# A change to a kernel

A Trainium2 kernel in Tile for eight cores. Each change is traced through the code before it is run; then its result is given, and at the end why.

## The inputs

From the reference program:

~~~python
D_MODEL = 1024
BATCH = 1
SEQ = 1024
DEPTH = 1
PLE_DIM = 256
N_DIFF_HEADS = 8
DIFF_HEAD_DIM = 64
DIFF_V_DIM = 2 * DIFF_HEAD_DIM
N_RET_HEADS = 4
RET_KEY_DIM = 128
RET_VAL_DIM = 2 * RET_KEY_DIM
D_FF = 4 * D_MODEL
Q_BLOCK = 128
RET_CHUNK = 128
EPS = 1e-6
DIFF_QK_W = N_DIFF_HEADS * 2 * DIFF_HEAD_DIM
DIFF_V_W = N_DIFF_HEADS * DIFF_V_DIM
RET_QK_W = N_RET_HEADS * RET_KEY_DIM
RET_V_W = N_RET_HEADS * RET_VAL_DIM
IN_SPLITS = (DIFF_QK_W, DIFF_QK_W, DIFF_V_W,
             RET_QK_W, RET_QK_W, RET_V_W, RET_V_W,
             D_MODEL, D_MODEL)
D_IN = sum(IN_SPLITS)
kernel_name = "hybrid_diffattn_retention_gated_block"
_drawn_inputs = setup_float32
def setup_float32(seed: int = 0) -> dict:
    key = jax.random.key(0)
    ks = jax.random.split(key, 24)
    f32 = jnp.float32
    nrm = lambda k, shape, s: (jax.random.normal(k, shape, f32) * s)
    gain = lambda k, shape: 1.0 + 0.02 * jax.random.normal(k, shape, f32)
    L = DEPTH
    return {
        "x": nrm(ks[0], (BATCH, SEQ, D_MODEL), 1.0),
        "p": nrm(ks[1], (DEPTH, BATCH, SEQ, PLE_DIM), 1.0),
        "g_mix": gain(ks[2], (L, D_MODEL)),
        "w_in": nrm(ks[3], (L, D_MODEL, D_IN), D_MODEL ** -0.5),
        "lam_q1": nrm(ks[4], (L, DIFF_HEAD_DIM), 0.1),
        "lam_k1": nrm(ks[5], (L, DIFF_HEAD_DIM), 0.1),
        "lam_q2": nrm(ks[6], (L, DIFF_HEAD_DIM), 0.1),
        "lam_k2": nrm(ks[7], (L, DIFF_HEAD_DIM), 0.1),
        "g_diff_sub": gain(ks[8], (L, DIFF_V_DIM)),
        "g_ret_sub": gain(ks[9], (L, N_RET_HEADS, RET_VAL_DIM)),
        "w_branch_diff": nrm(ks[10], (L, DIFF_V_W, D_MODEL), DIFF_V_W ** -0.5),
        "w_branch_ret": nrm(ks[11], (L, RET_V_W, D_MODEL), RET_V_W ** -0.5),
        "w_out": nrm(ks[12], (L, D_MODEL, D_MODEL), D_MODEL ** -0.5),
        "g_mlp": gain(ks[13], (L, D_MODEL)),
        "w_ff1": nrm(ks[14], (L, D_MODEL, D_FF), D_MODEL ** -0.5),
        "w_ff2": nrm(ks[15], (L, D_FF, D_MODEL), D_FF ** -0.5),
        "g_ple": gain(ks[16], (L, D_MODEL)),
        "w_ple_gate": nrm(ks[17], (L, D_MODEL, D_MODEL), D_MODEL ** -0.5),
        "w_ple": nrm(ks[18], (L, PLE_DIM, D_MODEL), PLE_DIM ** -0.5),
        "g_final": gain(ks[19], (D_MODEL,)),
    }
def setup_float32(seed=0):
    import zlib
    import numpy as np
    out = dict(_drawn_inputs(seed))
    spreads = {}
    factors = {'g_mix': 2.93,
     'lam_k1': 4.391,
     'lam_q2': 4.605,
     'g_diff_sub': 178.721,
     'g_ret_sub': 75.953,
     'g_mlp': 10.022,
     'g_ple': 200.0,
     'g_final': 22.994,
     'p': 8.0,
     'w_ple_gate': 8.0,
     'w_ple': 8.0}
    for name, (base, spread) in spreads.items():
        noise = np.random.default_rng([zlib.crc32(name.encode()), seed]).standard_normal(out[name].shape)
        drawn = base * np.exp(spread * noise) if base else spread * noise
        out[name] = __import__('jax').numpy.asarray(drawn.astype(out[name].dtype))
    for name, factor in factors.items():
        out[name] = (out[name] * factor).astype(out[name].dtype)
    return out
def setup_inputs():
    return {k: jnp.asarray(v).astype(jnp.bfloat16) for k, v in setup_float32(0).items()}
~~~

## The kernel

This version passes the check below. Lines that stand in the diff are not repeated here, as marked.

~~~python
import numpy as np
from contextlib import ExitStack
import concourse.bass as bass
import concourse.tile as tile
from concourse import mybir
F32 = mybir.dt.float32
F16 = mybir.dt.float16
BF16 = mybir.dt.bfloat16
ACT = mybir.ActivationFunctionType
ALU = mybir.AluOpType
GROUPS = [list(range(8))]
EPS = 1e-6
P = 128
NT = 8
def input_shard_spec():
    return {}
def _tables():
    f = np.float64
    ident = np.eye(P, dtype=np.float16)
    q = np.arange(P)[:, None].astype(f)
    u = np.arange(1024)[None, :].astype(f)
    bias = np.zeros((8, P, 1024), np.float16)
    for h in range(8):
        slope = 2.0 ** (-(h + 1))
        dist = q + 896 - u
# ... lines 26 to 38 stand in the diff
    out = outs[0]
    ident_np, bias_np, dm_np, cst_np = _tables()
    ident_d = nc.inline_tensor(ident_np, name="ident_tab")
    bias_d = nc.inline_tensor(bias_np, name="bias_tab")
    dm_d = nc.inline_tensor(dm_np, name="dm_tab")
    cst_d = nc.inline_tensor(cst_np, name="cst_tab")
    pid = nc.sync.partition_id()
    w_in = ins["w_in"]
# ... lines 47 to 59 stand in the diff
            r = []
            for j in range(src.shape[1] // 512):
                t = slot([P, NT, 512])
# ... lines 63 to 91 stand in the diff
        for t in range(4, 8):
            load_x(t)
        w_sec(wq[:, :, 256:384], pid * 128 + 2048)
        biasT = attn.tile([P, 1024], F16, name="biasT")
        nc.sync.dma_start(out=biasT[:], in_=bias_d[bass.ds(pid, 1), :, :].rearrange("o p f -> p (o f)"))
        lamt = const.tile([P, 4, 64], BF16, name="lamt")
        for j, n in enumerate(("lam_q1", "lam_k1", "lam_q2", "lam_k2")):
            nc.sync.dma_start(out=lamt[:, j, :], in_=ins[n][0, :].partition_broadcast(P))
# ... lines 100 to 112 stand in the diff
        nc.sync.dma_start(out=gcol[:, 0:1], in_=ins["g_diff_sub"][0, :].rearrange("(p o) -> p o", o=1))
        nc.sync.dma_start(
            out=gcol[:, 1:2],
# ... lines 116 to 158 stand in the diff
        kT = attn.tile([P, 1024], F16, name="kT")
# ... lines 160 to 184 stand in the diff
            ps = projT(wq, 1, c)
            nc.scalar.copy(kT[:, cs], ps[:])
            ps = mm.tile([P, 4, P], F32, name="ps", tag="mm")
            for t in range(4):
                for k in range(NT):
# ... lines 190 to 203 stand in the diff
            n = (i + 1) * P
            l2 = small.tile([P, 2], F32, name="l2")
            pexp = []
            for c in range(2):
                sc = big.tile([P, 1024], F32, name="sc", tag="big")
                for n0 in range(0, n, 512):
                    n1 = min(n, n0 + 512)
                    nc.tensor.matmul(sc[:, n0:n1], qz[:, c, i * P:(i + 1) * P], kT[:, n0:n1], start=True, stop=True)
                mx = small.tile([P, 1], F32, name="mx")
                nc.vector.tensor_tensor_reduce(
                    out=sc[:, :n], in0=sc[:, :n], in1=biasT[:, 1024 - n:], scale=-1.0, scalar=3.0e38,
                    op0=ALU.add, op1=ALU.min, accum_out=mx[:])
                pe = attn.tile([P, 1024], F16, name="pe", tag="pe", bufs=4)
                nc.scalar.activation(pe[:, :n], sc[:, :n], ACT.Exp, scale=-1.0, bias=mx[:], accum_out=l2[:, c:c + 1])
                pexp.append(pe)
            return pexp, l2
        def att_out(i, pexp, l2):
            n = (i + 1) * P
            rec = small.tile([P, 2], F32, name="rec")
            nc.vector.reciprocal(rec[:], l2[:])
            p0, p1 = pexp
            nc.vector.tensor_scalar(p0[:, :n], p0[:, :n], rec[:, 0:1], None, ALU.mult)
            nc.vector.tensor_scalar(p1[:, :n], p1[:, :n], rec[:, 1:2], neglam[:], ALU.mult, ALU.mult)
            nc.vector.tensor_tensor(p0[:, :n], p0[:, :n], p1[:, :n], ALU.add)
            aT = attn.tile([P, NT, P], F16, name="aT", tag="aT", bufs=2)
            pa = at.tile([P, NT, P], F16, name="pa", tag="at")
            for k in range(i + 1):
                nc.tensor.transpose(pa[:, k, :], p0[:, k * P:(k + 1) * P], ident[:])
            nc.scalar.copy(aT[:, 0:i + 1, :], pa[:, 0:i + 1, :])
# ... lines 233 to 413 stand in the diff
~~~

## The check

Each version is built for the chip and then run in the instruction-level simulator with its race detector on. The run must end, and the outputs must be finite and agree with the reference within bounds. A version can fail by a data race, a semaphore race, a deadlock, NaN or inf, wrong values, a read of memory that it has not written, or a refusal by the build. The simulator fills memory that was never written with NaN and refuses most reads of bytes that still belong to an earlier tile. Tile gives a tile its slot at its first write; tiles of one tag take their slots in the order in which the code first writes them, while other ready work may be reordered; a deadlock over slots is found when the kernel is built. The race detector takes semaphore waits and drains, with what follows from them, as order. Queue order serves between TensorE's matmuls and transposes, except in the row-tile case below; on another engine it does not order a compute instruction's write after an earlier compute instruction's read, whatever the distance. It also counts as data races, when nothing orders them, two engines on one PSUM bank and 32-partition quadrant, reads included; two matmuls from different row tiles of one tiling mode into one bank and quadrant; and two Pool instructions in which different Q7 cores both read or both write the same 16 partitions, the cores being counted from each operand's start partition. A wait on an engine's compute instruction covers its earlier compute instructions. Most reads of SBUF or PSUM bytes last written under another tensor's name are refused, padding included.

## Change 1, to the kernel above

~~~diff
--- before.py
+++ after.py
@@ -26,13 +26,14 @@
         bias[h] = np.where(dist >= 0, -slope * dist, -60000.0).astype(np.float16)
     m = np.arange(P).astype(f)
     dm = np.zeros((8, P, P), np.float16)
-    cst = np.zeros((8, P, 4), np.float32)
+    cst = np.zeros((8, P, 12), np.float32)
     for c in range(8):
         g = np.log(1.0 - 2.0 ** (-5.0 - (c // 2)))
         dm[c] = np.where(m[None, :] >= m[:, None], np.exp(-g * (m[:, None] + 1)), 0.0)
         cst[c, :, 0] = np.exp(g * (P - 1 - m))
         cst[c, :, 1] = np.exp(g * (m + 1))
         cst[c, :, 2] = np.exp(g * P)
+        cst[c, :, 4 + 2 * (c // 2):6 + 2 * (c // 2)] = 1.0
     return ident, bias, dm, cst
 def kernel(tc, ins, outs):
     nc = tc.nc
@@ -47,13 +48,13 @@
     with ExitStack() as st:
         const = st.enter_context(tc.sbuf_pool(name="const", bufs=1))
         ring = st.enter_context(tc.sbuf_pool(name="ring", bufs=13))
-        work = st.enter_context(tc.sbuf_pool(name="work", bufs=2))
         small = st.enter_context(tc.sbuf_pool(name="small", bufs=4))
         attn_stack = ExitStack()
         attn = attn_stack.enter_context(tc.sbuf_pool(name="attn", bufs=1))
-        big = st.enter_context(tc.psum_pool(name="big", bufs=2))
-        mm = st.enter_context(tc.psum_pool(name="mm", bufs=2))
-        at = st.enter_context(tc.psum_pool(name="at", bufs=2))
+        ps_stack = ExitStack()
+        big = ps_stack.enter_context(tc.psum_pool(name="big", bufs=2))
+        mm = ps_stack.enter_context(tc.psum_pool(name="mm", bufs=2))
+        at = ps_stack.enter_context(tc.psum_pool(name="at", bufs=2))
         def slot(shape, dt=BF16):
             return ring.tile(shape, dt, name="w", tag="w")
         def load_cols(src):
@@ -63,29 +64,24 @@
                 nc.sync.dma_start(out=t[:], in_=src[:, j * 512:(j + 1) * 512].rearrange("(k p) c -> p k c", p=P))
                 r.append(t)
             return r
-        def load_rows(src):
-            r = []
-            for j in range(src.shape[0] // 512):
-                t = slot([P, 4, 1024])
-                nc.sync.dma_start(out=t[:], in_=src[j * 512:(j + 1) * 512, :].rearrange("(k p) c -> p k c", p=P))
-                r.append(t)
-            return r
         def w_sec(dst, off):
             nc.sync.dma_start(
                 out=dst, in_=w_in[0, :, bass.ds(off, P)].rearrange("(k p) c -> p k c", p=P)
             )
         head = pid // 2
-        odd = pid % 2
         ident = const.tile([P, P], F16, name="ident")
-        gmix = attn.tile([P, 1024], BF16, name="gmix")
         xs = [slot([P, 4, 1024]) for _ in range(2)]
         def load_x(t):
             nc.sync.dma_start(out=xs[t // 4][:, t % 4, :], in_=ins["x"][0, t * P:(t + 1) * P, :])
         load_x(0)
+        load_x(1)
+        grow = const.tile([32, P], BF16, name="grow")
         nc.sync.dma_start(out=ident[:], in_=ident_d[:, :])
-        nc.sync.dma_start(out=gmix[:], in_=ins["g_mix"][0, :].partition_broadcast(P))
-        for t in range(1, 4):
-            load_x(t)
+        for j, n in enumerate(("g_mix", "g_mlp", "g_ple", "g_final")):
+            src = ins[n][:] if n == "g_final" else ins[n][0, :]
+            nc.sync.dma_start(out=grow[j * 8:(j + 1) * 8, :], in_=src.rearrange("(k p) -> k p", p=P))
+        load_x(2)
+        load_x(3)
         wq = slot([P, NT, 384])
         w_sec(wq[:, :, 0:128], pid * 128)
         w_sec(wq[:, :, 128:256], pid * 128 + 1024)
@@ -100,13 +96,12 @@
         wr = slot([P, NT, 256])
         w_sec(wr[:, :, 0:128], head * 128 + 3072)
         w_sec(wr[:, :, 128:256], head * 128 + 3584)
-        wv = slot([P, NT, 384])
+        wv = slot([P, NT, 256])
         w_sec(wv[:, :, 0:128], pid * 128 + 4096)
-        w_sec(wv[:, :, 128:256], head * 256 + odd * (-128) + 4224)
-        w_sec(wv[:, :, 256:384], pid * 128 + 5120)
+        w_sec(wv[:, :, 128:256], pid * 128 + 5120)
         dmT = attn.tile([P, P], F16, name="dmT")
         nc.sync.dma_start(out=dmT[:], in_=dm_d[bass.ds(pid, 1), :, :].rearrange("o p f -> p (o f)"))
-        cst = const.tile([P, 4], F32, name="cst")
+        cst = const.tile([P, 12], F32, name="cst")
         nc.sync.dma_start(out=cst[:], in_=cst_d[bass.ds(pid, 1), :, :].rearrange("o p f -> p (o f)"))
         kdec, qdec, cdec = cst[:, 0:1], cst[:, 1:2], cst[:, 2:3]
         gcol = const.tile([P, 2], BF16, name="gcol")
@@ -116,43 +111,51 @@
             in_=ins["g_ret_sub"].rearrange("l h v -> (l h v)")[bass.ds(pid * 128, 128)].rearrange("(p o) -> p o", o=1),
         )
         hT = [ring.tile([P, NT, 512], F16, name="hT", tag="hT", bufs=2) for _ in range(2)]
-        xown = const.tile([P, 1024], BF16, name="xown")
+        xown = attn.tile([P, 1024], BF16, name="xown")
         nc.sync.dma_start(out=xown[:], in_=ins["x"][0, bass.ds(pid * 128, 128), :])
-        pown = const.tile([P, 256], BF16, name="pown")
+        pown = attn.tile([P, 256], BF16, name="pown")
         nc.sync.dma_start(out=pown[:], in_=ins["p"][0, 0, bass.ds(pid * 128, 128), :])
         wga = load_cols(w_in[0, :, 6144:7168])
         wgr = load_cols(w_in[0, :, 7168:8192])
-        wpl = const.tile([P, 2, 1024], BF16, name="wpl")
+        wpl = attn.tile([P, 2, 1024], BF16, name="wpl")
         nc.sync.dma_start(out=wpl[:], in_=ins["w_ple"][0, :, :].rearrange("(k p) c -> p k c", p=P))
         wbr = load_cols(ins["w_branch_ret"][0, :, :])
         wbd = load_cols(ins["w_branch_diff"][0, :, :])
-        gbc = {}
-        for n in ("g_mlp", "g_ple", "g_final"):
-            gbc[n] = const.tile([P, 1024], BF16, name=n)
-            src = ins[n][:] if n == "g_final" else ins[n][0, :]
-            nc.sync.dma_start(out=gbc[n][:], in_=src.partition_broadcast(P))
         wo = load_cols(ins["w_out"][0, :, :])
         wf1 = load_cols(ins["w_ff1"][0, :, :])
-        wf2 = load_rows(ins["w_ff2"][0, :, :])
+        wf2 = {}
+        for b, fh in ((0, 0), (1, 0), (0, 1), (1, 1), (2, 0), (2, 1), (3, 0), (3, 1)):
+            t = wf2[b, fh] = slot([P, 16, 256])
+            nc.sync.dma_start(out=t[:], in_=ins["w_ff2"][0, fh * 2048:(fh + 1) * 2048, b * 256:(b + 1) * 256]
+                              .rearrange("(k p) c -> p k c", p=P))
         wpg = load_cols(ins["w_ple_gate"][0, :, :])
-        mhalf = const.tile([P, 1], F32, name="mhalf")
+        mhalf = const.tile([P, P], F32, name="mhalf")
         nc.vector.memset(mhalf[:], -0.5)
+        ones = const.tile([P, P], BF16, name="ones")
+        nc.vector.memset(ones[:], 1.0)
+        identb = const.tile([P, P], BF16, name="identb")
+        nc.vector.tensor_copy(identb[:], ident[:])
         gc32 = const.tile([P, 2], F32, name="gc32")
         lprod = const.tile([P, 2, 64], F32, name="lprod")
         lsum = const.tile([P, 2], F32, name="lsum")
         lexp = const.tile([P, 2], F32, name="lexp")
         neglam = const.tile([P, 1], F32, name="neglam")
+        gT = const.tile([P, 4, NT], F32, name="gT")
+        pg = at.tile([P, 32], BF16, name="pg", tag="at")
+        nc.tensor.transpose(pg[:], grow[:], identb[0:32, 0:32])
+        nc.vector.tensor_copy(gT[:], pg[:].rearrange("p (j k) -> p j k", k=NT))
+        G_MLP, G_PLE = 1.0 / 16, 1.0 / 256
+        nc.vector.tensor_scalar(gT[:, 1, :], gT[:, 1, :], G_MLP, None, ALU.mult)
+        nc.vector.tensor_scalar(gT[:, 2, :], gT[:, 2, :], G_PLE, None, ALU.mult)
+        nc.vector.tensor_scalar(gT[:, 3, :], gT[:, 3, :], G_PLE, None, ALU.mult)
+        def rstd_to(r, ss, n, scale=1.0):
+            s2 = scale * scale
+            nc.vector.tensor_scalar(r, ss, s2 / n, EPS * s2, ALU.mult, ALU.add)
+            nc.gpsimd.tensor_tensor(r, r, mhalf[:, 0:r.shape[1]], ALU.pow)
         def rstd_of(ss, n, name):
             r = small.tile([P, 1], F32, name=name)
-            nc.vector.tensor_scalar(r[:], ss, 1.0 / n, EPS, ALU.mult, ALU.add)
-            nc.gpsimd.tensor_tensor(r[:], r[:], mhalf[:], ALU.pow)
+            rstd_to(r[:], ss, n)
             return r
-        def transpose8(dst, src):
-            pt = at.tile([P, NT, P], F16, name="pt", tag="at")
-            for k in range(NT):
-                nc.tensor.transpose(pt[:, k, :], src[:, k * P:(k + 1) * P], ident[:])
-            nc.scalar.copy(dst[:, 0:4], pt[:, 0:4])
-            nc.vector.tensor_copy(dst[:, 4:8], pt[:, 4:8])
         qz = attn.tile([P, 2, 1024], F16, name="qz")
         nc.gpsimd.memset(qz[64:128, 0, :], 0.0)
         nc.gpsimd.memset(qz[0:64, 1, :], 0.0)
@@ -160,25 +163,39 @@
         vv = attn.tile([P, NT, P], F16, name="vv")
         qrT = attn.tile([P, 1024], F16, name="qrT")
         krT = attn.tile([P, 1024], F16, name="krT")
-        vr = attn.tile([P, NT, 256], F16, name="vr")
+        vr = attn.tile([P, NT, P], F16, name="vr")
         sil = attn.tile([P, NT, P], F16, name="sil")
+        def normed(xt):
+            sq = attn.tile([P, 1024], BF16, name="sq", tag="sq", bufs=1)
+            ss = small.tile([P, 1], F32, name="ss")
+            nc.scalar.activation(sq[:], xt, ACT.Square, accum_out=ss[:])
+            r = rstd_of(ss[:], 1024, "r")
+            h = attn.tile([P, 1024], F16, name="h", tag="h", bufs=4)
+            nc.vector.tensor_scalar(h[:], xt, r[:], None, ALU.mult)
+            return h
+        def start(c):
+            hs = [normed(xs[c][:, t, :]) for t in range(4)]
+            for k2 in range(4):
+                pool, tag = ((mm, "mm"), (at, "at"))[k2 % 2]
+                pt = pool.tile([P, 2, 512], F16, name="pt", tag=tag)
+                for k in range(2):
+                    for t in range(4):
+                        nc.tensor.transpose(pt[:, k, t * P:(t + 1) * P],
+                                            hs[t][:, (k2 * 2 + k) * P:(k2 * 2 + k + 1) * P], ident[:])
+                for k in range(2):
+                    kk = k2 * 2 + k
+                    if k2 % 2 == 0:
+                        nc.vector.tensor_scalar(hT[c][:, kk, :], pt[:, k, :], gT[:, 0, kk:kk + 1], None, ALU.mult)
+                    else:
+                        nc.scalar.activation(hT[c][:, kk, :], pt[:, k, :], ACT.Copy, scale=gT[:, 0, kk:kk + 1])
         def projT(w, j, c):
             ps = mm.tile([P, 512], F32, name="ps", tag="mm")
             for k in range(NT):
                 nc.tensor.matmul(ps[:], w[:, k, j * P:(j + 1) * P], hT[c][:, k, :],
                                  start=(k == 0), stop=(k == NT - 1))
             return ps
-        for c in range(2):
+        def proj_attn(c):
             cs = slice(c * 512, (c + 1) * 512)
-            for t in range(c * 4, c * 4 + 4):
-                xt = xs[c][:, t % 4, :]
-                sq = work.tile([P, 1024], BF16, name="sq", tag="sq", bufs=1)
-                ss = small.tile([P, 1], F32, name="ss")
-                nc.scalar.activation(sq[:], xt, ACT.Square, accum_out=ss[:])
-                r = rstd_of(ss[:], 1024, "r")
-                h = work.tile([P, 1024], F16, name="h", tag="h")
-                nc.vector.scalar_tensor_tensor(h[:], xt, r[:], gmix[:], ALU.mult, ALU.mult)
-                transpose8(hT[c][:, :, (t % 4) * P:(t % 4 + 1) * P], h)
             ps = projT(wq, 0, c)
             nc.scalar.activation(qz[0:64, 0, cs], ps[0:64, :], ACT.Copy, scale=0.125)
             nc.vector.tensor_scalar(qz[64:128, 1, cs], ps[64:128, :], 0.125, None, ALU.mult)
@@ -190,14 +207,6 @@
                     nc.tensor.matmul(ps[:, t, :], hT[c][:, k, t * P:(t + 1) * P], wq[:, k, 256:384],
                                      start=(k == 0), stop=(k == NT - 1))
             nc.vector.tensor_copy(vv[:, c * 4:c * 4 + 4, :], ps[:])
-        hown = const.tile([P, NT, P], F16, name="hown")
-        nc.vector.tensor_scalar(gc32[:, 0:1], gcol[:, 0:1], 0.8, None, ALU.mult)
-        nc.vector.tensor_copy(gc32[:, 1:2], gcol[:, 1:2])
-        for j in range(2):
-            nc.vector.tensor_tensor(lprod[:, j, :], lamt[:, 2 * j, :], lamt[:, 2 * j + 1, :], ALU.mult)
-        nc.vector.reduce_sum(lsum[:], lprod[:], axis=mybir.AxisListType.X)
-        nc.scalar.activation(lexp[:], lsum[:], ACT.Exp)
-        nc.vector.scalar_tensor_tensor(neglam[:], lexp[:, 1:2], -0.2, lexp[:, 0:1], ALU.add, ALU.subtract)
         yaT = attn.tile([P, NT, P], F16, name="yaT")
         yaA = const.tile([P, NT, P], F16, name="yaA")
         def att_scores(i):
@@ -233,181 +242,281 @@
             po = at.tile([P, P], F32, name="po", tag="at")
             for k in range(i + 1):
                 nc.tensor.matmul(po[:], aT[:, k, :], vv[:, k, :], start=(k == 0), stop=(k == i))
-            sq2 = attn.tile([P, 256], F32, name="sq2", tag="sq2", bufs=2)
+            sq2 = attn.tile([P, P], F32, name="sq2", tag="sq2", bufs=2)
             ss = small.tile([P, 1], F32, name="ss")
-            nc.scalar.activation(sq2[:, 0:128], po[:], ACT.Square, accum_out=ss[:])
+            nc.scalar.activation(sq2[:], po[:], ACT.Square, accum_out=ss[:])
             r = rstd_of(ss[:], 128, "r")
             y16 = attn.tile([P, P], F16, name="y16", tag="y16", bufs=2)
             nc.vector.tensor_scalar(y16[:], po[:], r[:], None, ALU.mult)
             pt = at.tile([P, P], F16, name="pt2", tag="at")
             nc.tensor.transpose(pt[:], y16[:], ident[:])
             nc.scalar.activation(yaT[:, i, :], pt[:], ACT.Copy, scale=gc32[:, 0:1])
-        prev = None
-        for i in range(NT):
-            cur = att_scores(i)
-            if prev is not None:
-                att_out(i - 1, *prev)
-            prev = cur
-        att_out(NT - 1, *prev)
+        pend = []
+        def attention(i):
+            if i < NT:
+                pend.append((i, *att_scores(i)))
+            if i == NT or len(pend) > 1:
+                att_out(*pend.pop(0))
+        yrT = attn.tile([P, NT, P], F16, name="yrT")
+        yrA = const.tile([P, NT, P], F16, name="yrA")
+        R = attn.tile([P, P], F32, name="R")
+        R16 = attn.tile([P, NT, P], F16, name="R16")
+        pos = attn.tile([P, NT, P], F32, name="pos")
+        ssr = attn.tile([P, NT], F32, name="ssr")
+        def proj_ret(c):
+            cs = slice(c * 512, (c + 1) * 512)
+            ps = projT(wr, 0, c)
+            nc.scalar.copy(qrT[:, cs], ps[:])
+            ps = projT(wr, 1, c)
+            nc.scalar.activation(krT[:, cs], ps[:], ACT.Copy, scale=float(128 ** -0.5))
+            for t in range(0, 4, 2):
+                ps = mm.tile([P, 2, 256], F32, name="ps", tag="mm")
+                for j in range(2):
+                    for k in range(NT):
+                        nc.tensor.matmul(ps[:, j, :], hT[c][:, k, (t + j) * P:(t + j + 1) * P], wv[:, k, :],
+                                         start=(k == 0), stop=(k == NT - 1))
+                g = c * 4 + t
+                nc.scalar.copy(vr[:, g:g + 2, :], ps[:, :, 0:128])
+                th = attn.tile([P, 2, P], F32, name="th", tag="th", bufs=2)
+                nc.scalar.activation(th[:], ps[:, :, 128:256], ACT.Tanh, scale=0.5)
+                nc.vector.scalar_tensor_tensor(sil[:, g:g + 2, :], th[:], 1.0, ps[:, :, 128:256], ALU.add, ALU.mult)
+        def retention(c):
+            ps = mm.tile([P, 4, P], F32, name="ps", tag="mm")
+            pk = mm.tile([P, 4, P], F16, name="pk", tag="mm")
+            for j in range(4):
+                cs = slice((c * 4 + j) * P, (c * 4 + j + 1) * P)
+                nc.tensor.matmul(ps[:, j, :], krT[:, cs], qrT[:, cs], start=True, stop=True)
+            for j in range(4):
+                cs = slice((c * 4 + j) * P, (c * 4 + j + 1) * P)
+                nc.tensor.transpose(pk[:, j, :], krT[:, cs], ident[:])
+            s16 = attn.tile([P, 4, P], F16, name="s16", tag="s16", bufs=2)
+            nc.vector.tensor_tensor(s16[:], ps[:], dmT[:].unsqueeze(1).broadcast_to([P, 4, P]), ALU.mult)
+            kd = attn.tile([P, 4, P], F16, name="kd", tag="kd", bufs=2)
+            nc.scalar.activation(kd[:], pk[:], ACT.Copy, scale=kdec)
+            pr = mm.tile([P, 4, P], F32, name="pr", tag="mm")
+            for j in range(4):
+                nc.tensor.matmul(pr[:, j, :], kd[:, j, :], vr[:, c * 4 + j, :], start=True, stop=True)
+            for j in range(4):
+                i = c * 4 + j
+                if i == NT - 1:
+                    break
+                if i == 0:
+                    nc.vector.tensor_copy(R[:], pr[:, 0, :])
+                else:
+                    nc.vector.scalar_tensor_tensor(R[:], R[:], cdec, pr[:, j, :], ALU.mult, ALU.add)
+                nc.gpsimd.tensor_copy(R16[:, i + 1, :], R[:])
+            po = mm.tile([P, 4, P], F32, name="po", tag="mm")
+            for j in range(4):
+                i = c * 4 + j
+                cs = slice(i * P, (i + 1) * P)
+                nc.tensor.matmul(po[:, j, :], s16[:, j, :], vr[:, i, :], start=True, stop=(i == 0))
+                if i > 0:
+                    nc.tensor.matmul(po[:, j, :], qrT[:, cs], R16[:, i, :], start=False, stop=True)
+            nc.scalar.activation(pos[:, c * 4:c * 4 + 4, :], po[:], ACT.Copy, scale=qdec)
+            for j in range(4):
+                i = c * 4 + j
+                sq2 = attn.tile([P, P], F32, name="sq2", tag="sq2", bufs=2)
+                nc.scalar.activation(sq2[:], pos[:, i, :], ACT.Square, accum_out=ssr[:, i:i + 1])
+        def ret_out():
+            ssA = attn.tile([P, 8, NT], F32, name="ssA")
+            with tc.collective(replica_groups=GROUPS, shared_outs=[ssA[:]], sems=1) as cc:
+                (recv,) = cc.sems
+                inc = cc.remote_dma_broadcast_einops(ssA[:], ssr[:], remote_sem=recv, repeat="R p f -> S p R f")
+                cc.wait_inc(recv, inc, acquire=[ssA[:]])
+            ssM = attn.tile([P, NT, 8], F32, name="ssM")
+            nc.vector.tensor_tensor(ssM[:], ssA[:].rearrange("p r f -> p f r"),
+                                    cst[:, 4:12].unsqueeze(1).broadcast_to([P, NT, 8]), ALU.mult)
+            rr = attn.tile([P, NT], F32, name="rr")
+            nc.vector.reduce_sum(rr[:], ssM[:], axis=mybir.AxisListType.X)
+            rstd_to(rr[:], rr[:], 256)
+            y8 = attn.tile([P, NT, P], F16, name="y8", tag="h", bufs=4)
+            for i in range(NT):
+                nc.vector.scalar_tensor_tensor(y8[:, i, :], pos[:, i, :], rr[:, i:i + 1], sil[:, i, :], ALU.mult, ALU.mult)
+            pt = mm.tile([P, NT, P], F16, name="pt8", tag="mm")
+            for i in range(NT):
+                nc.tensor.transpose(pt[:, i, :], y8[:, i, :], ident[:])
+            nc.scalar.activation(yrT[:], pt[:], ACT.Copy, scale=gc32[:, 1:2])
         def a2a(dst, src):
             with tc.collective(replica_groups=GROUPS, shared_outs=[dst[:]], sems=1) as cc:
                 (recv,) = cc.sems
                 inc = cc.remote_dma_broadcast_einops(dst[:], src[:], remote_sem=recv, rearrange="R p S f -> S p R f")
                 cc.wait_inc(recv, inc, acquire=[dst[:]])
-        for c in range(2):
-            cs = slice(c * 512, (c + 1) * 512)
-            ps = projT(wr, 0, c)
-            nc.scalar.copy(qrT[:, cs], ps[:])
-            ps = projT(wr, 1, c)
-            nc.scalar.activation(krT[:, cs], ps[:], ACT.Copy, scale=float(128 ** -0.5))
-            for t in range(c * 4, c * 4 + 4):
-                ps = mm.tile([P, 512], F32, name="ps", tag="mm")
-                for k in range(NT):
-                    nc.tensor.matmul(ps[:, 0:384], hT[c][:, k, (t % 4) * P:(t % 4 + 1) * P], wv[:, k, :],
-                                     start=(k == 0), stop=(k == NT - 1))
-                nc.scalar.copy(vr[:, t, :], ps[:, 0:256])
-                th = attn.tile([P, P], F32, name="th", tag="th", bufs=2)
-                nc.scalar.activation(th[:], ps[:, 256:384], ACT.Tanh, scale=0.5)
-                nc.vector.tensor_scalar(th[:], th[:], 0.5, 0.5, ALU.mult, ALU.add)
-                nc.vector.tensor_tensor(sil[:, t, :], ps[:, 256:384], th[:], ALU.mult)
-        yrT = attn.tile([P, NT, P], F16, name="yrT")
-        yrA = const.tile([P, NT, P], F16, name="yrA")
-        R = attn.tile([P, 256], F32, name="R")
-        for i in range(NT):
-            cs = slice(i * P, (i + 1) * P)
-            ps = mm.tile([P, P], F32, name="ps", tag="mm")
-            nc.tensor.matmul(ps[:], krT[:, cs], qrT[:, cs], start=True, stop=True)
-            s16 = attn.tile([P, P], F16, name="s16", tag="s16", bufs=2)
-            nc.vector.tensor_tensor(s16[:], ps[:], dmT[:], ALU.mult)
-            po = mm.tile([P, 256], F32, name="po", tag="mm")
-            nc.tensor.matmul(po[:], s16[:], vr[:, i, :], start=True, stop=(i == 0))
-            if i > 0:
-                nc.tensor.matmul(po[:], qrT[:, cs], R16[:], start=False, stop=True)
-            if i < NT - 1:
-                pk = mm.tile([P, P], F16, name="pk", tag="mm")
-                nc.tensor.transpose(pk[:], krT[:, cs], ident[:])
-                kd = attn.tile([P, P], F16, name="kd", tag="kd", bufs=2)
-                nc.scalar.activation(kd[:], pk[:], ACT.Copy, scale=kdec)
-                pr = mm.tile([P, 256], F32, name="pr", tag="mm")
-                nc.tensor.matmul(pr[:], kd[:], vr[:, i, :], start=True, stop=True)
-                if i == 0:
-                    nc.vector.tensor_copy(R[:], pr[:])
-                else:
-                    nc.vector.scalar_tensor_tensor(R[:], R[:], cdec, pr[:], ALU.mult, ALU.add)
-                R16 = attn.tile([P, 256], F16, name="R16", tag="R16", bufs=2)
-                nc.gpsimd.tensor_copy(R16[:], R[:])
-            sq2 = attn.tile([P, 256], F32, name="sq2", tag="sq2", bufs=2)
-            ss = small.tile([P, 1], F32, name="ss")
-            nc.scalar.activation(sq2[:], po[:], ACT.Square, scale=qdec, accum_out=ss[:])
-            r = rstd_of(ss[:], 256, "r")
-            nc.vector.tensor_tensor(r[:], r[:], qdec, ALU.mult)
-            y16 = attn.tile([P, P], F16, name="y16", tag="y16", bufs=2)
-            nc.vector.scalar_tensor_tensor(y16[:], po[:, 0:128], r[:], sil[:, i, :], ALU.mult, ALU.mult)
-            pt = mm.tile([P, P], F16, name="pt2", tag="mm")
-            nc.tensor.transpose(pt[:], y16[:], ident[:])
-            nc.scalar.activation(yrT[:, i, :], pt[:], ACT.Copy, scale=gc32[:, 1:2])
-        xo = work.tile([P, 1024], BF16, name="sq", tag="sq", bufs=1)
-        ss = small.tile([P, 1], F32, name="ss")
-        nc.scalar.activation(xo[:], xown[:], ACT.Square, accum_out=ss[:])
-        r = rstd_of(ss[:], 1024, "r")
-        h = work.tile([P, 1024], F16, name="h", tag="h")
-        nc.vector.scalar_tensor_tensor(h[:], xown[:], r[:], gmix[:], ALU.mult, ALU.mult)
-        transpose8(hown, h)
-        def rowmm(lhs, ws, half, nk=NT):
-            ps = mm.tile([P, 512], F32, name="ps", tag="mm")
-            for k in range(nk):
-                nc.tensor.matmul(ps[:], lhs[:, k, :], ws[half][:, k, :], start=(k == 0), stop=(k == nk - 1))
-            return ps
-        sg = const.tile([P, 2, 1024], F16, name="sg")
-        for j, w in enumerate((wga, wgr)):
+        start(0)
+        proj_attn(0)
+        start(1)
+        nc.vector.tensor_scalar(gc32[:, 0:1], gcol[:, 0:1], 0.8, None, ALU.mult)
+        nc.vector.tensor_scalar(gc32[:, 1:2], gcol[:, 1:2], 0.5, None, ALU.mult)
+        for j in range(2):
+            nc.vector.tensor_tensor(lprod[:, j, :], lamt[:, 2 * j, :], lamt[:, 2 * j + 1, :], ALU.mult)
+        nc.vector.reduce_sum(lsum[:], lprod[:], axis=mybir.AxisListType.X)
+        nc.scalar.activation(lexp[:], lsum[:], ACT.Exp)
+        nc.vector.scalar_tensor_tensor(neglam[:], lexp[:, 1:2], -0.2, lexp[:, 0:1], ALU.add, ALU.subtract)
+        attention(0)
+        attention(1)
+        proj_attn(1)
+        attention(2)
+        attention(3)
+        proj_ret(0)
+        retention(0)
+        attention(4)
+        proj_ret(1)
+        attention(5)
+        retention(1)
+        attention(6)
+        ret_out()
+        a2a(yrA, yrT)
+        attention(7)
+        attention(8)
+        a2a(yaA, yaT)
+        xT = const.tile([P, NT, P], BF16, name="xT")
+        pt = at.tile([P, NT, P], BF16, name="ptx", tag="at")
+        for k in range(NT):
+            nc.tensor.transpose(pt[:, k, :], xown[:, k * P:(k + 1) * P], identb[:])
+        nc.vector.tensor_copy(xT[:], pt[:])
+        h = normed(xown[:])
+        pt = at.tile([P, NT, P], F16, name="pth", tag="at")
+        for k in range(NT):
+            nc.tensor.transpose(pt[:, k, :], h[:, k * P:(k + 1) * P], ident[:])
+        hown = attn.tile([P, NT, P], F16, name="hown", tag="h", bufs=4)
+        xg = const.tile([P, NT, P], F32, name="xg")
+        nc.vector.tensor_tensor(hown[:], pt[:], gT[:, 0, :].unsqueeze(2).broadcast_to([P, NT, P]), ALU.mult)
+        nc.gpsimd.tensor_tensor(xg[:], xT[:], gT[:, 1, :].unsqueeze(2).broadcast_to([P, NT, P]), ALU.mult)
+        sg = const.tile([P, 2, NT, P], F16, name="sg")
+        for a, w in enumerate((wga, wgr)):
             for hf in range(2):
-                ps = rowmm(hown, w, hf)
-                d = sg[:, j, hf * 512:(hf + 1) * 512]
+                ps = mm.tile([P, 4, P], F32, name="ps", tag="mm")
+                for j in range(4):
+                    for k in range(NT):
+                        nc.tensor.matmul(ps[:, j, :], w[hf][:, k, j * P:(j + 1) * P], hown[:, k, :],
+                                         start=(k == 0), stop=(k == NT - 1))
+                d = sg[:, a, hf * 4:hf * 4 + 4, :]
                 nc.scalar.activation(d, ps[:], ACT.Tanh, scale=0.5)
                 nc.vector.tensor_scalar(d, d, 0.5, 0.5, ALU.mult, ALU.add)
-        pp = const.tile([P, 1024], F32, name="pp")
-        p16 = const.tile([P, 256], F16, name="p16")
+        p16 = attn.tile([P, 256], F16, name="p16")
         nc.vector.tensor_copy(p16[:], pown[:])
         ppt = mm.tile([P, 2, P], F16, name="ppt", tag="mm")
         for k in range(2):
             nc.tensor.transpose(ppt[:, k, :], p16[:, k * P:(k + 1) * P], ident[:])
-        pT = const.tile([P, 2, P], F16, name="pT")
+        pT = attn.tile([P, 2, P], F16, name="pT")
         nc.vector.tensor_copy(pT[:], ppt[:])
+        hp = const.tile([P, NT, P], F32, name="hp")
         for hf in range(2):
-            ps = rowmm(pT, [wpl[:, :, 0:512], wpl[:, :, 512:1024]], hf, nk=2)
-            nc.scalar.copy(pp[:, hf * 512:(hf + 1) * 512], ps[:])
-        a2a(yaA, yaT)
-        a2a(yrA, yrT)
+            ps = mm.tile([P, 4, P], F32, name="ps", tag="mm")
+            for j in range(4):
+                n = hf * 4 + j
+                for k in range(2):
+                    nc.tensor.matmul(ps[:, j, :], wpl[:, k, n * P:(n + 1) * P], pT[:, k, :], start=(k == 0), stop=(k == 1))
+            nc.scalar.activation(hp[:, hf * 4:hf * 4 + 4, :], ps[:], ACT.Copy, scale=0.5)
+        ps_stack.close()
         attn_stack.close()
         late = st.enter_context(tc.sbuf_pool(name="late", bufs=1, reuse_waits="tile"))
-        mixed = late.tile([P, 1024], F32, name="mixed")
-        m16 = late.tile([P, 1024], F16, name="m16")
-        for hf in range(2):
-            s = slice(hf * 512, (hf + 1) * 512)
-            ps = rowmm(yaA, wbd, hf)
-            nc.vector.tensor_tensor(mixed[:, s], ps[:], sg[:, 0, s], ALU.mult)
-        for hf in range(2):
-            s = slice(hf * 512, (hf + 1) * 512)
-            ps = rowmm(yrA, wbr, hf)
-            tmp = late.tile([P, 512], F32, name="tmp", tag="tmp", bufs=2)
-            nc.vector.tensor_tensor(tmp[:], ps[:], sg[:, 1, s], ALU.mult)
-            nc.vector.tensor_tensor(m16[:, s], tmp[:], mixed[:, s], ALU.add)
-        rowT = late.tile([P, NT, P], F16, name="rowT")
-        transpose8(rowT, m16)
-        x1 = late.tile([P, 1024], F32, name="x1")
-        for hf in range(2):
-            s = slice(hf * 512, (hf + 1) * 512)
-            ps = rowmm(rowT, wo, hf)
-            nc.vector.tensor_tensor(x1[:, s], ps[:], xown[:, s], ALU.add)
-        def norm_rows(dst, src, g):
-            sq = work.tile([P, 1024], BF16, name="sq", tag="sq", bufs=1)
-            ss = small.tile([P, 1], F32, name="ss")
-            nc.scalar.activation(sq[:], src[:], ACT.Square, accum_out=ss[:])
-            r = rstd_of(ss[:], 1024, "r")
-            nc.vector.scalar_tensor_tensor(dst[:], src[:], r[:], gbc[g][:], ALU.mult, ALU.mult)
-        h2 = work.tile([P, 1024], F16, name="h", tag="h")
-        norm_rows(h2, x1, "g_mlp")
-        h2T = late.tile([P, NT, P], F16, name="h2T")
-        transpose8(h2T, h2)
+        rp = st.enter_context(tc.psum_pool(name="rp", bufs=8, reuse_waits="tile"))
+        def bank():
+            return rp.tile([P, 512], F32, name="b", tag="b")
+        def stage(w, rhs, evict, ks=6):
+            pss = [bank() for _ in range(4)]
+            for lo, hi in ((0, ks), (ks, NT)):
+                for n in range(4):
+                    for k in range(lo, hi):
+                        nc.tensor.matmul(pss[n][:, 0:P], w[0][:, k, n * P:(n + 1) * P], rhs[:, k, :],
+                                         start=(k == 0), stop=(k == NT - 1))
+                    if hi == NT:
+                        evict(n, pss[n][:, 0:P])
+            for n in range(4, 8):
+                ps = bank()
+                for k in range(NT):
+                    nc.tensor.matmul(ps[:, 0:P], w[1][:, k, (n - 4) * P:(n - 3) * P], rhs[:, k, :],
+                                     start=(k == 0), stop=(k == NT - 1))
+                evict(n, ps[:, 0:P])
+        mr = late.tile([P, NT, P], F32, name="mr")
+        m16 = late.tile([P, NT, P], F16, name="m16")
+        def ev_ret(n, ps):
+            nc.vector.tensor_tensor(mr[:, n, :], ps, sg[:, 1, n, :], ALU.mult)
+        def ev_diff(n, ps):
+            t = late.tile([P, P], F32, name="t", tag="t", bufs=3)
+            nc.vector.tensor_tensor(t[:], ps, sg[:, 0, n, :], ALU.mult)
+            nc.vector.tensor_tensor(m16[:, n, :], t[:], mr[:, n, :], ALU.add)
+        stage(wbr, yrA, ev_ret)
+        stage(wbd, yaA, ev_diff)
+        x1T = late.tile([P, NT, P], F32, name="x1T")
+        x1g = late.tile([P, NT, P], F16, name="x1g")
+        ss1 = bank()
+        def ssq_add(acc, src, n):
+            sq = late.tile([P, P], BF16, name="sqb", tag="sqb", bufs=3)
+            nc.scalar.activation(sq[:], src, ACT.Square)
+            nc.tensor.matmul(acc, ones[:], sq[:], start=(n == 0), stop=(n == NT - 1))
+        def ev_out(n, ps):
+            nc.vector.scalar_tensor_tensor(x1g[:, n, :], ps, gT[:, 1, n:n + 1], xg[:, n, :], ALU.mult, ALU.add)
+            nc.vector.tensor_tensor(x1T[:, n, :], ps, xT[:, n, :], ALU.add)
+            ssq_add(ss1[:, 0:P], x1T[:, n, :], n)
+        stage(wo, m16, ev_out)
+        r1 = late.tile([P, P], F32, name="r1")
+        rstd_to(r1[:], ss1[:, 0:P], 1024, G_MLP)
         fT = late.tile([P, 32, P], F16, name="fT")
+        r1b = r1[:].unsqueeze(1).broadcast_to([P, 4, P])
+        def ev_ff1(b, ps):
+            u = late.tile([P, 4, P], F32, name="u", tag="u", bufs=2)
+            nc.vector.tensor_tensor(u[:], ps[:].rearrange("p (j r) -> p j r", j=4), r1b, ALU.mult)
+            nc.vector.scalar_tensor_tensor(fT[:, b * 4:b * 4 + 4, :], u[:], 0.0, u[:], ALU.max, ALU.mult)
         for b in range(8):
-            ps = mm.tile([P, 4, P], F32, name="ps", tag="mm")
+            ps = bank()
             for j in range(4):
                 for k in range(NT):
-                    nc.tensor.matmul(ps[:, j, :], wf1[b][:, k, j * P:(j + 1) * P], h2T[:, k, :],
+                    nc.tensor.matmul(ps[:, j * P:(j + 1) * P], wf1[b][:, k, j * P:(j + 1) * P], x1g[:, k, :],
                                      start=(k == 0), stop=(k == NT - 1))
-            rl = late.tile([P, 4, P], F32, name="rl", tag="rl", bufs=2)
-            nc.scalar.activation(rl[:], ps[:], ACT.Relu)
-            nc.vector.tensor_tensor(fT[:, b * 4:b * 4 + 4, :], rl[:], rl[:], ALU.mult)
-        x2 = late.tile([P, 1024], F32, name="x2")
-        px = big.tile([P, 2, 512], F32, name="px", tag="big")
-        for f in range(32):
-            for hf in range(2):
-                nc.tensor.matmul(px[:, hf, :], fT[:, f, :], wf2[f // 4][:, f % 4, hf * 512:(hf + 1) * 512],
-                                 start=(f == 0), stop=(f == 31))
-        for hf in range(2):
-            s = slice(hf * 512, (hf + 1) * 512)
-            nc.vector.tensor_tensor(x2[:, s], px[:, hf, :], x1[:, s], ALU.add)
-        h3 = work.tile([P, 1024], F16, name="h", tag="h")
-        norm_rows(h3, x2, "g_ple")
-        h3T = late.tile([P, NT, P], F16, name="h3T")
-        transpose8(h3T, h3)
-        x3 = late.tile([P, 1024], F32, name="x3")
-        for hf in range(2):
-            s = slice(hf * 512, (hf + 1) * 512)
-            ps = rowmm(h3T, wpg, hf)
-            gt = late.tile([P, 512], F32, name="gt", tag="tmp", bufs=2)
-            nc.scalar.activation(gt[:], ps[:], ACT.Tanh, scale=0.5)
-            nc.vector.tensor_scalar(gt[:], gt[:], 0.5, 0.5, ALU.mult, ALU.add)
-            nc.vector.tensor_tensor(gt[:], gt[:], pp[:, s], ALU.mult)
-            nc.vector.tensor_tensor(x3[:, s], gt[:], x2[:, s], ALU.add)
-        yo = late.tile([P, 1024], BF16, name="yo")
-        norm_rows(yo, x3, "g_final")
+            ev_ff1(b, ps)
+        x2T = late.tile([P, NT, P], F32, name="x2T")
+        x2g = late.tile([P, NT, P], F16, name="x2g")
+        ss2 = bank()
+        def ev_ff2(n, ps):
+            nc.vector.tensor_tensor(x2T[:, n, :], ps, x1T[:, n, :], ALU.add)
+            nc.vector.tensor_scalar(x2g[:, n, :], x2T[:, n, :], gT[:, 2, n:n + 1], None, ALU.mult)
+            ssq_add(ss2[:, 0:P], x2T[:, n, :], n)
+        def ff2_half(ps, n, fh):
+            w = wf2[n // 2, fh]
+            for f in range(16):
+                nc.tensor.matmul(ps[:, 0:P], w[:, f, (n % 2) * P:(n % 2 + 1) * P], fT[:, fh * 16 + f, :],
+                                 start=(fh == 0 and f == 0), stop=(fh == 1 and f == 15))
+        pss = [bank() for _ in range(4)]
+        for fh in range(2):
+            for n in range(4):
+                ff2_half(pss[n], n, fh)
+                if fh:
+                    ev_ff2(n, pss[n][:, 0:P])
+        for n in range(4, 8):
+            ps = bank()
+            ff2_half(ps, n, 0)
+            ff2_half(ps, n, 1)
+            ev_ff2(n, ps[:, 0:P])
+        r2 = late.tile([P, P], F32, name="r2")
+        rstd_to(r2[:], ss2[:, 0:P], 1024, G_PLE)
+        x3g = late.tile([P, NT, P], F16, name="x3g")
+        ss3 = bank()
+        pts = [rp.tile([P, 4, P], F16, name="pt3", tag="b") for _ in range(2)]
+        nc.vector.tensor_tensor(x2T[:], x2T[:], hp[:], ALU.add)
+        def ev_ple(n, ps):
+            u = late.tile([P, P], F32, name="gu", tag="t", bufs=3)
+            nc.vector.tensor_tensor(u[:], ps, r2[:], ALU.mult)
+            nc.scalar.activation(u[:], u[:], ACT.Tanh, scale=0.5)
+            nc.vector.tensor_tensor(u[:], u[:], hp[:, n, :], ALU.mult)
+            x3 = late.tile([P, P], F32, name="x3", tag="x3", bufs=3)
+            nc.vector.tensor_tensor(x3[:], u[:], x2T[:, n, :], ALU.add)
+            sq = late.tile([P, P], BF16, name="sqb", tag="sqb", bufs=3)
+            nc.scalar.activation(sq[:], x3[:], ACT.Square)
+            nc.tensor.matmul(ss3[:, 0:1], sq[:], ones[:, 0:1], start=(n == 0), stop=(n == NT - 1))
+            nc.gpsimd.tensor_scalar(x3g[:, n, :], x3[:], gT[:, 3, n:n + 1], None, ALU.mult)
+            nc.tensor.transpose(pts[n // 4][:, n % 4, :], x3g[:, n, :], ident[:])
+        stage(wpg, x2g, ev_ple)
+        r3 = late.tile([P, 1], F32, name="r3")
+        rstd_to(r3[:], ss3[:, 0:1], 1024, G_PLE)
+        yo = [late.tile([P, 512], BF16, name=f"yo{i}") for i in range(2)]
+        nc.scalar.activation(yo[0][:], pts[0][:].rearrange("p j r -> p (j r)"), ACT.Copy, scale=r3[:])
+        nc.vector.tensor_scalar(yo[1][:], pts[1][:].rearrange("p j r -> p (j r)"), r3[:], None, ALU.mult)
         every = [ring.tile([P, NT, 512], BF16, name="every", tag="hT", bufs=2) for _ in range(2)]
         with tc.collective(replica_groups=GROUPS, shared_outs=[e[:] for e in every], sems=2) as cc:
             for hf in range(2):
                 inc = cc.remote_dma_broadcast_einops(
-                    every[hf][:], yo[:, hf * 512:(hf + 1) * 512], remote_sem=cc.sems[hf], repeat="R p f -> S p R f")
+                    every[hf][:], yo[hf][:], remote_sem=cc.sems[hf], repeat="R p f -> S p R f")
                 cc.wait_inc(cc.sems[hf], inc, acquire=[every[hf][:]])
         for hf in range(2):
             nc.sync.dma_start(out=out[0, :, hf * 512:(hf + 1) * 512].rearrange("(r p) f -> p r f", p=P), in_=every[hf][:])
~~~

### Trace

1. Hunks in order.
- `cst` grows to 12 columns, with a pair mask in 4..11.
- Pool `work` goes; the PSUM pools move to `ps_stack`.
- `load_rows` and `gmix` go; `grow` [32,128] collects four gains.
- `wv` shrinks to 256 columns.
- `xown`, `pown`, `wpl` move to `attn`; `wf2` becomes eight [P,16,256] slots.
- `mhalf` becomes [P,P]; `ones`, `identb`, `gT` and `rstd_to` are new.
- `start`, `proj_attn`, `attention`, `proj_ret`, `retention` and `ret_out` replace loops; `ssA` is a new collective target.
- The tail works on transposed activations, in an eight-bank pool `rp`.

2. Gains. Four DMAs fill `grow[j*8:(j+1)*8, :]`, so all 32 partitions are written. `pg` is [128,32] bf16 from bf16 `grow` and `identb[0:32, 0:32]`; `identb` is copied from the loaded `ident`. Column j*8+k holds gain j, chunk k, which is what `(j k)` with k=8 reads back. The width of 32 is even with unit step, so the 2-byte pairing the Trainium skill's PSUM page describes for transposes puts each element at its own address.

3. Scales. `rstd_to` with scale s gives (s²(ss/n+eps))^-0.5 = rstd/s. `x1g` carries g/16 and `r1` carries rstd·16; `x2g` and `x3g` carry 1/256 and `r2`, `r3` carry 256. These cancel. For fp16 range, g_ple near 200 becomes 0.78, g_mlp near 10 becomes 0.63, and g_final becomes 0.09. With x1 and x2 in the hundreds, nothing comes near 65504. The squared ReLU of values with spread 10 reaches a few thousand.

4. Half heads. Each core now holds 128 of a head's 256 values, so is the norm still over 256? `ssr[:, i:i+1]` receives all eight sums, four per `retention` call. `ssA[p,r,f]` gets every rank's; the mask for c=5 sets columns 8..9, that is ranks 4 and 5, the pair of head 2. `rstd_to(rr[:], rr[:], 256)` closes it. `sil` is now (tanh+1)·x, twice silu, and `gc32[:, 1:2]` carries 0.5. `pos` already includes `qdec`.

5. State. For c=0, j=0..3 writes R16[1..4]; for c=1, j=0..2 writes R16[5..7], and i=7 breaks. The second matmul reads R16[i] for i=1..7, so R16[0] is never read. Each overwrite of `R` follows the Pool copy's read, a dependency Tile tracks.

6. Written bits in `po`. Four groups share a bank: j start=True, then j start=False, then j+1 start=True. Could j+1's start be hoisted above j's waiting second matmul and clear its bits, so that the partial sum is overwritten? Both write one PSUM tile, and two TensorE instructions on a bank keep queue order, so the group closes first. In program order the columns come out right. Tails such as `pss` open four groups, but in four banks, and `ss1`, `ss2`, `ss3` have banks of their own.

7. Slots in `mm` (2): ps, pk, pr, po. `pr` waits for ps (released by `s16`) or pk (released by `kd`), and `po` takes the other. No cycle. Tag `h` (4): `start` writes four h tiles and then transposes them; `start(1)` takes them after release; then y8, h, hown. Tag `pe` (4): `attention(i)` adds two and then pops i-1, so four is the peak. `attention(8)` pops 7.

8. Banks in `rp` (8). In `stage(wo, ...)`, pss takes four, `ss1` is first written at `ev_out(0)` as the fifth, and n=4,5,6 take three; n=7 needs pss[0], already evicted. In `stage(wpg, ...)` the live tiles are four pss, ss3, pts[0], then n=4 and pts[1]; evictions free the rest. ACT's Square precedes the ones matmul and depends on Vector's eviction and, for a slot of `sqb`, on an earlier ones matmul that stands before it in the code, so TensorE's order forms no cycle.

9. Weight ring (13). First writes: xs 2, wq, wr, wv, wga 2, wgr 2, wbr 2, wbd 2 make 13. wo 2 and wf1[0..2] take the slots of xs, wq, wr, wv; wf1[3] waits for wga, now read after `ret_out`'s collective. Would loads block the collective? In the old code wf1[7] needed wbr or wbd, read only after the exchange, while its load stood before it in the code; a load awaiting a slot therefore does not hold up a collective. wf2's load order (0,0),(1,0),(0,1),(1,1),(2,0)... is the order of use.

10. SBUF in bytes, padded to 32.
- ring: 15·8192 = 122880.
- const: ident, grow, ones, identb 1024; lamt, mhalf, lprod 1536; cst 64; gcol, gc32, lsum, lexp, neglam 160; gT 128; yaA, yrA, xT 6144; xg, sg, hp 12288. Sum 21344.
- small: five tags of 4·32 = 640.
- attn: biasT, dmT, xown, pown, wpl 8960; qz 4096; kT, vv, qrT, krT, vr, sil 12288; sq 2048; h 8192; yaT 2048; pe 8192; aT 4096; sq2 1024; y16 512; yrT 2048; R 512; R16 2048; pos 4096; ssr 32; s16, kd, th 6144; ssA, ssM 512; rr 32; p16, pT 1024. Sum 67904.

Total 212768. The Trainium skill's SBUF page leaves about 208 KiB, 212992 bytes. It fits by 224 bytes, provided nothing else is reserved. `late` needs about 40 KiB, below attn.

11. Closed-pool reads. After `attn_stack.close()` the tail reads sg, xg, xT, hp, gT, yaA, yrA, ident, ones and mhalf, all const. xown, wpl and hown are last read before. `ssA` is fully received before its memory is reused, by `cc.wait_inc(recv, inc, acquire=[ssA[:]])`.

12. Operands. Pool ops read only SBUF (`xT`, `gT`, `x3`, `mhalf`, `R` and the `r` that `rstd_to` is given). Vector ops have at most one PSUM input: `ev_out` has ps plus xg; `sil` has th plus ps. `yo` reads pts[0] on ACT and pts[1] on Vector, different banks. In `proj_ret`, Vector's read of ps depends on `th`, so ACT's reads are over first. In `start`, each pt has one reader engine.

13. Pool cores. All new Pool operands span 128 partitions from 0, so core k keeps partitions 16k onward. The two half-tile `qz` memsets are unchanged and, as before, precede the first `pow`; the change adds no partial-partition Pool access.

14. Tail algebra. `hp` is half of p·w_ple; x2T gains hp after `ev_ff2`'s reads, and x3 = tanh·hp + x2 + hp, the sigmoid gate. `ss3` uses sq as the stationary operand, so sums land per row, matching `r3` as a per-partition scale after the transposes back.

15. Weighing. No fault was followed to its end. The riskiest new access is the grouped `po` bank with the late R16 matmul, closed by TensorE order within one PSUM tile; next is the 224-byte space margin, where a refusal would come first if more is reserved. The forecast is a pass.

Verdict before the run: it passes the check (chance of passing: 75 in 100).

### Result

The version passed the check.

## Why change 1 passed

A near version was refused by the build:

~~~text
ValueError: Not enough space for pool "attn" with 70.3125 kb per partition, max_allocated=0 in MemoryType.SB. There was 66.375 kb per partition left
Pool allocated at kernel.py:63
~~~

From that version to this one:

~~~diff
--- before.py
+++ after.py
@@ -330,5 +330,5 @@
             nc.vector.reduce_sum(rr[:], ssM[:], axis=mybir.AxisListType.X)
             rstd_to(rr[:], rr[:], 256)
-            y8 = attn.tile([P, NT, P], F16, name="y8")
+            y8 = attn.tile([P, NT, P], F16, name="y8", tag="h", bufs=4)
             for i in range(NT):
                 nc.vector.scalar_tensor_tensor(y8[:, i, :], pos[:, i, :], rr[:, i:i + 1], sil[:, i, :], ALU.mult, ALU.mult)
@@ -378,5 +378,5 @@
         for k in range(NT):
             nc.tensor.transpose(pt[:, k, :], h[:, k * P:(k + 1) * P], ident[:])
-        hown = attn.tile([P, NT, P], F16, name="hown")
+        hown = attn.tile([P, NT, P], F16, name="hown", tag="h", bufs=4)
         xg = const.tile([P, NT, P], F32, name="xg")
         nc.vector.tensor_tensor(hown[:], pt[:], gT[:, 0, :].unsqueeze(2).broadcast_to([P, NT, P]), ALU.mult)
~~~

The version holds most narrowly on SBUF space. `y8` and `hown` are 8 × 128 × 2 = 2048 bytes per partition each, and both are declared with `tag="h", bufs=4`, the tag that `normed` uses for its [P, 1024] F16 tiles of the same size. Tiles of one tag share its slots, so these two add nothing to pool `attn`.

In the near version both lines lack the tag, so each takes a default tag of its own, 4096 bytes more. The message gives 70.3125 KiB = 72000 bytes wanted and 66.375 KiB = 67968 bytes left. Taking 4096 off gives 67904, which fits by 64 bytes. The deciding rule is the builder's: the whole pool must fit in what the pools before it leave. It comes from the message.

Sharing is also sound in time. The first eight `h` tiles are read only by the transposes in `start(0)` and `start(1)`. `y8` is the ninth first write, the `h` of `xown` the tenth and `hown` the eleventh. Four slots cover them, because the last read of each earlier tile is a transpose that stands in the code before the first write that takes its slot, so a wait for a slot closes no cycle.

On a chip. No chip run of this version is shown, and a pass in the simulator leaves that open.

The trace in hindsight. The forecast was right. Step 10 decided it: its `attn` sum of 67904 bytes agrees with the message, since 72000 − 4096 = 67904.

Its margin is wrong. "It fits by 224 bytes", repeated in step 15 as "the 224-byte space margin", should be 64, from 67968 − 67904. Step 10 counted 144864 bytes in the other pools against a limit of 212992; the message implies 144864 + 67968 = 212832, so 160 bytes fewer are left than step 10 counted. Where they go is not printed, and step 10 left room for this with "provided nothing else is reserved".

The result settles the space doubt and step 9's doubt about loads and the collective. Step 9 rested on an inference from the old load order.

To carry over. When a change adds tiles to a nearly full SBUF pool, sum the pool in bytes by tag, and check that each tile put on an existing tag is no larger than that tag's size and that its wait for a slot closes no cycle.
